# A change to a kernel

A Trainium2 kernel in Tile. Each change is traced through the code before it is run; then its result is given, and at the end why.

## The inputs

From the reference program:

~~~python
D_MODEL = 1024
BATCH = 1
SEQ = 256
DEPTH = 1
GRID_W = 64
D_MIX = D_MODEL
EPS = 1e-6
CONV_W = 256
CONV_K = 3
NA_HEADS = 4
NA_DH = 64
NA_W = NA_HEADS * NA_DH
NA_KH = 8
NA_KW = 16
GDN_HEADS = 4
GDN_DK = 128
GDN_DV = 128
GDN_W = GDN_HEADS * GDN_DV
GDN_CONV_K = 3
GDN_CHUNK = 64
GDN_QKV = 2 * GDN_HEADS * GDN_DK + GDN_W
IN_SPLITS = (CONV_W, CONV_W, CONV_W, NA_W, NA_W, NA_W, GDN_QKV, GDN_W, 2 * GDN_HEADS, 2 * GDN_HEADS)
D_IN = 3 * CONV_W + 3 * NA_W + GDN_QKV + GDN_W + 4 * GDN_HEADS
N_GROUPS = 4
EXPERTS_PER_GROUP = 8
N_EXPERTS = N_GROUPS * EXPERTS_PER_GROUP
TOP_K = 2
D_EXPERT = 512
MOE_BLOCK = 256
GLA_HEADS = 4
GLA_DK = 64
GLA_DV = 128
GLA_RANK = 16
GLA_TAU = 16.0
GLA_CHUNK = 64
MOBA_HEADS = 8
MOBA_HD = 64
MOBA_BLOCK = 256
MOBA_TOPK = 3
MOBA_QCHUNK = 64
ROPE_THETA = 10000.0
MIX_WIDTH = GLA_HEADS * GLA_DV + MOBA_HEADS * MOBA_HD
IN_WIDTH = sum(IN_SPLITS_2)
PEER_HEADS = 8
PEER_NKEYS = 128
PEER_N = PEER_NKEYS * PEER_NKEYS
PEER_QDIM = 256
def setup_inputs(seed=0):
    out = dict(first_inputs(seed))
    for name, value in second_inputs(seed + 1).items():
        if name != "x":
            out[name + "_2"] = value
    return out
def setup_inputs(seed=0):
    import zlib
    import numpy as np
    out = dict(_drawn_inputs(seed))
    spreads = {}
    factors = {'norm_mix_w': 4.188,
     'norm_ffn_w': 3.7,
     'na_rpb': 7.917,
     'gdn_a_log': 2.82,
     'gdn_norm_w': 8.0,
     'router_group_b': 8.0,
     'router_expert_b': 28.648,
     'norm1_w_2': 3.247,
     'gla_b_alpha_2': 3.115,
     'gla_out_norm_w_2': 6.069,
     'moba_q_norm_w_2': 8.0,
     'moba_k_norm_w_2': 8.0,
     'mix_scale_2': 16.398,
     'norm2_w_2': 64.0,
     'peer_w_query_2': 3.62,
     'peer_subkeys_2': 3.635,
     'peer_u_2': 4.283,
     'peer_v_2': 3.717}
    for name, (base, spread) in spreads.items():
        noise = np.random.default_rng([zlib.crc32(name.encode()), seed]).standard_normal(out[name].shape)
        drawn = base * np.exp(spread * noise) if base else spread * noise
        out[name] = __import__('jax').numpy.asarray(drawn.astype(out[name].dtype))
    for name, factor in factors.items():
        out[name] = (out[name] * factor).astype(out[name].dtype)
    return out
~~~

## The kernel

This version passes the check below. Parts that the changes do not touch are left out, as marked.

~~~python
from contextlib import ExitStack
import numpy as np
import concourse.bass as bass
import concourse.tile as tile
from concourse import mybir
F32 = mybir.dt.float32
F32R = mybir.dt.float32r
I32 = mybir.dt.int32
U32 = mybir.dt.uint32
U8 = mybir.dt.uint8
AF = mybir.ActivationFunctionType
OP = mybir.AluOpType
AX = mybir.AxisListType
T = 256
# ... lines 15 to 53 left out
def _constants():
    i = np.arange(128)
    p, c = i[:, None], i[None, :]
    same = (p // 64) == (c // 64)
# ... lines 58 to 70 left out
    half = 32
    inv = (10000.0 ** (-np.arange(half, dtype=np.float32) / np.float32(half))).astype(np.float32)
    ang = np.arange(T, dtype=np.float32)[:, None] * inv[None, :]
    cs = np.stack([np.cos(ang), np.sin(ang)], 1).astype(np.float32)
    cs = cs.reshape(2, 128, 2, half).transpose(1, 0, 2, 3)
# ... lines 76 to 155 left out
def tile_body(tc, A, out, dbg=None):
# ... lines 157 to 159 left out
    with ctx:
        cp = ctx.enter_context(tc.tile_pool(name="const", bufs=1))
        ring = ctx.enter_context(tc.tile_pool(name="ring", bufs=3))
        keep = ctx.enter_context(tc.tile_pool(name="keep", bufs=1))
        sm = ctx.enter_context(tc.tile_pool(name="small", bufs=2))
        rings, late = [ring], ExitStack()
        bigx = ctx.enter_context(ExitStack())
        psx = ctx.enter_context(ExitStack())
        psp = [psx.enter_context(tc.tile_pool(name="ps", bufs=8, space=bass.MemoryType.PSUM))]
        def bank():
            return psp[-1].tile([128, 512], F32, name="bank", tag="bank")
        def slot(src, n=0):
            t = rings[n].tile([128, 4096], F32, name="w", tag="w")
            nc.sync.dma_start(t, src)
            return t
        eload = []
        def expert_load():
            n = len(eload)
            if n < 96:
                eload.append(slot(A["exw"][n // 12, n % 12], (1, 0, 2, 2, 0, 0, 3, 3, 4)[n % 9]))
# ... lines 180 to 186 left out
        class Parts:
            def __init__(self, pool, views, lane, after):
                self.pool, self.views, self.lane, self.after = pool, views, lane, after
                self.parts, self.used = [], 0
            def split(self):
                n = len(self.parts)
                if n < len(self.views):
# ... lines 194 to 198 left out
                    self.parts.append(hl_)
                    self.after(n)
            def take(self):
                self.used += 1
                return self.parts[self.used - 1]
# ... lines 204 to 208 left out
        def show(name, ap):
            if dbg is not None and name in dbg:
# ... lines 211 to 216 left out
        def rsqrt(v, out_, n, tiles=None):
            run(rsqrt_ops(v, out_, n, tiles))
        def rsqrt_ops(v, out_, n, tiles=None):
            y, a = tiles or (sm.tile([128, n], F32, name="rs_y", tag=f"rs_y{n}"), sm.tile([128, n], F32, name="rs_a", tag=f"rs_a{n}"))
# ... lines 221 to 223 left out
            for it in range(3):
                o = out_ if it == 2 else y
                ops += [lambda: V.tensor_tensor(out=a, in0=y, in1=y, op=OP.mult),
                        lambda: V.scalar_tensor_tensor(out=a, in0=a, scalar=-0.5, in1=v, op0=OP.mult, op1=OP.mult),
                        lambda o=o: V.scalar_tensor_tensor(out=o, in0=a, scalar=1.5, in1=y, op0=OP.add, op1=OP.mult)]
            return ops
        def run(*lists):
            marks = sorted((((i + 0.5) / len(ops), n, i) for n, ops in enumerate(lists) for i in range(len(ops))))
            for _, n, i in marks:
                lists[n][i]()
        class Tiles:
            def __init__(self, tiles):
                self.free, self.used = tiles, []
            def __call__(self, *shape):
                t = v = self.free.pop(0)
                if shape:
                    d = " ".join("abc"[:len(shape)])
                    v = t.rearrange(f"p ({d}) -> p {d}", **dict(zip("abc", shape)))
                self.used.append((v, t))
                return v
            def put(self, *views):
                for v in views:
                    i = next(i for i, u in enumerate(self.used) if u[0] is v)
                    self.free.append(self.used.pop(i)[1])
        cm = cp.tile([128, len(_CN), 128], F32, name="cm")
        C = {n: cm[:, i, :] for i, n in enumerate(_CN)}
        ident = C["ident"]
        lev = cp.tile([128, 2, 128], U8, name="lev")
        crow = cp.tile([128, 768], F32, name="crow")
        ncols = cp.tile([128, 48], F32, name="ncols")
        nmixc, nffnc, n1c, n2c, mixc, fnc = (ncols[:, 8 * i:8 * i + 8] for i in range(6))
        x1 = keep.tile([128, 2, D], F32, name="x1")
        g2b = keep.tile([128, D], F32, name="g2b")
        colA = keep.tile([128, 4, 8], F32, name="colA")
        bcol = keep.tile([128, 32], F32, name="bcol")
        wr = keep.tile([128, 8, 36], F32, name="wr")
        rb = keep.tile([128, 36], F32, name="rb")
        rr2 = keep.tile([128, 2], F32, name="rr2")
        def half_square(src, t, i):
            if i == 0:
                sqs[t] = sm.tile([128, 2], F32, name="ss2", tag="ss2")
            S.activation(out=bank(), in_=src[:, t, i * 512:(i + 1) * 512], func=AF.Square, accum_out=sqs[t][:, i:i + 1])
        sqs = {}
        def row_rstd(src, t, done=False, rr=None):
            if not done:
                half_square(src, t, 0)
                half_square(src, t, 1)
            s2 = sqs.pop(t)
            ss = sm.tile([128, 1], F32, name="ss", tag="ss")
            V.tensor_tensor(out=ss, in0=s2[:, 0:1], in1=s2[:, 1:2], op=OP.add)
            V.tensor_scalar(ss, ss, 1.0 / D, EPS, op0=OP.mult, op1=OP.add)
            if rr is None:
                rr = sm.tile([128, 1], F32, name="rr", tag="rr")
            rsqrt(ss, rr, 1)
            return rr
        def transposed(src, t, dst, evac, ts=None):
            for q in range(2):
                pt = bank()
                for i in range(4):
                    k = 4 * q + i
                    PE.transpose(pt[:, i * 128:(i + 1) * 128], src[:, t if ts is None else ts, k * 128:(k + 1) * 128], ident)
                for i in range(4):
                    evac(4 * q + i, dst[:, 4 * q + i, t * 128:(t + 1) * 128], pt[:, i * 128:(i + 1) * 128])
        mid = ctx.enter_context(tc.tile_pool(name="mid", bufs=1, side="right"))
        xT2 = mid.tile([128, 8, T], F32, name="xT2")
        r = mid.tile([128, 2, D], F32, name="r")
        M = mid.tile([128, 2, 32], F32, name="M")
        gt = mid.tile([128, 2, 32], F32, name="gt")
        rank = mid.tile([128, 2, 32], F32, name="rank")
        cnt = mid.tile([128, 1], F32, name="cnt")
        cni = mid.tile([128, 1], I32, name="cni")
        rank2 = mid.tile([128, 2, 32], F32, name="rank2")
        Pm0 = mid.tile([128, 2, 4, 32], F32, name="Pm0")
        def places(Pm, g_, rk):
            for t in range(2):
                V.tensor_tensor(out=Pm[:, t], in0=rk[:, t, 4 * g_:4 * g_ + 4, None].to_broadcast([128, 4, 32]),
                                in1=crow[:, None, 0:32].to_broadcast([128, 4, 32]), op=OP.is_equal)
            return Pm
        def ev_ffn(k, o, i, act):
            if act:
# ... lines 304 to 317 stand in the diff
                    k = n * q + i
                    for t in range(2):
                        mm(px[:, i * 128:(i + 1) * 128], r[:, t, k * 128:(k + 1) * 128],
                           Pm[:, t].rearrange("p e r -> p (e r)"), start=(t == 0), stop=(t == 1))
                for i in range(n):
                    ev_ffn(n * q + i, xs[:, n * q + i], px[:, i * 128:(i + 1) * 128], q % 2)
            parts = [lambda q=q: part(q) for q in range(8 // n)]
            if n == 4:
                for f_ in parts:
                    f_()
                parts = []
            return xs, Pm, es, parts
        with ExitStack() as pa:
            if MANUAL_A:
                pa.enter_context(tc.manual_schedule(engines=MANUAL_A if isinstance(MANUAL_A, set) else None))
            P = pa.enter_context(tc.tile_pool(name="pa", bufs=1, side="right"))
            W = pa.enter_context(tc.tile_pool(name="paw", bufs=2, side="right"))
            ml = Tiles([P.tile([128, 512], F32, name=f"l{i}") for i in range(6)])
            borrowed = [P.tile([128, 512], F32, name=f"s{i}") for i in range(2)]
            parts, early = pa.enter_context(ExitStack()), ExitStack()
            XA = parts.enter_context(tc.tile_pool(name="pas", bufs=3, side="right"))
            HP = parts.enter_context(tc.tile_pool(name="pah", bufs=1, side="right"))
            MP = early.enter_context(tc.tile_pool(name="pam", bufs=1, side="right"))
            m2 = Tiles([MP.tile([128, 512], F32, name=f"m{i}") for i in range(MBUF)])
            m2.free += borrowed
            rings.append(bigx.enter_context(tc.tile_pool(name="ring2", bufs=1)))
            big = rings[1].tile([128, 4096], F32, name="w", tag="w")
            mb = Tiles([big[:, i * 512:(i + 1) * 512] for i in range(8)])
            DR = pa.enter_context(tc.tile_pool(name="pad", bufs=1, space=bass.MemoryType.DRAM))
            flat = lambda t: t.rearrange("p a b -> p (a b)")
            h4 = lambda t: t.rearrange("p (h s) -> p h s", h=4)
            zt = m2(4, 128)
            G.memset(zt, 0.0)
            xn = xT2
            hh = HP.tile([128, 8, T], F32R, name="hh")
            hl = HP.tile([128, 8, T], F32R, name="hl")
            nc.sync.dma_start(xn, A["xT"])
            nc.sync.dma_start(cm[:, :6], A["c_mats"][:, :6])
            cT = P.tile([128, 8], F32, name="cT")
            S.dma_start(cT, A["cT"])
            S.dma_start(bcol, A["bcol"])
            S.dma_start(ncols, A["ncols"])
            srcs = [("mod", 0, 0), ("mod", 1, 1), ("in", 0, 2), ("mod", 2, 0), ("mod", 3, 1), ("in", 2, 0), ("in", 6, 1), ("in", 3, 2), ("in", 4, 0),
                    ("modT", 0, 1), ("modT", 1, 2), ("mod", 4, 1), ("mod", 5, 2), ("mod", 6, 1), ("in", 5, 0), ("mod", 7, 2), ("modT", 2, 1), ("modT", 3, 2),
                    ("out", 0, 1), ("out", 1, 2)]
            aps = {"mod": lambda i: A["wada"][i // 4, i % 4], "in": lambda i: A["win"][i], "modT": lambda i: A["wadaT"][i], "out": lambda i: A["wout"][i]}
            slots = [ring.tile([128, 4096], F32, name="w", tag="w") for _ in range(3)]
            free, loaded, limit = {0, 1, 2}, {}, [8]
            def finish(*src):
                if src:
                    free.add(next(s for n, i, s in srcs if (n, i) == src))
                while len(loaded) < min(len(srcs), limit[0]) and srcs[len(loaded)][2] in free:
                    n, i, s = srcs[len(loaded)]
                    free.remove(s)
                    loaded[n, i] = slots[s]
                    nc.sync.dma_start(loaded[n, i], aps[n](i))
            finish()
            def take(n, i):
                return loaded[n, i]
            wab = P.tile([128, 8, 32], F32, name="wab")
            S.dma_start(wab, A["wab"])
            glog = P.tile([128, 16], F32, name="glog")
            S.dma_start(glog, vec("glog", 0, 16))
            cw = P.tile([128, 14, 3], F32, name="cw")
            S.dma_start(cw, A["convw"])
            th = W.tile([128, 8], F32, name="cth", bufs=1)
            S.activation(out=th, in_=cT, func=AF.Tanh, scale=0.5)
            V.scalar_tensor_tensor(out=th, in0=th, scalar=1.0, in1=cT, op0=OP.add, op1=OP.mult)
            cond = P.tile([128, 8, 32], F32, name="cond")
            V.tensor_scalar(cond, th[:, :, None].to_broadcast([128, 8, 32]), 0.5, None, op0=OP.mult)
            def mod_gate(ps, s):
                w = take("mod", 4 + s).rearrange("p (k j f) -> p k j f", k=2, j=4)
                for kk in range(2):
                    for j in range(4):
                        mm(ps[32 * j:32 * j + 32, :], cond[:, 2 * s + kk, :], w[:, kk, j, :],
                           start=(s == 0 and kk == 0), stop=(s == 3 and kk == 1))
                finish("mod", 4 + s)
            def mod_mix(ps, s):
                w = take("mod", s).rearrange("p (k j f) -> p k j f", k=4, j=4)
                for kk in range(4):
# ... lines 398 to 420 left out
            def block(i, q):
                def view():
                    if i == 1:
                        return (x1, r)[q // 2].rearrange("p a b -> p (a b)").rearrange("p (k f) -> p k f", k=8)[:, :, q % 2 * 128:q % 2 * 128 + 128]
                    w = take("out" if i > 6 else "in", i % 7).rearrange("p (k f) -> p k f", k=8)
# ... lines 426 to 434 left out
            def projF(o, mid=None):
                h, l = wp.take()
# ... lines 437 to 443 left out
                if wp.used < 5 or len(wp.parts) > 6:
# ... lines 445 to 485 left out
            wk = take("in", 0).rearrange("p (k f) -> p k f", k=8)
# ... lines 487 to 529 left out
            nab = {h: xT2[:, 2 * h:2 * h + 2] for h in range(4)}
# ... lines 531 to 578 left out
            def f_z(q):
                if q == 0:
                    cur["z"] = bank(), bank()
                w = take("in", 6).rearrange("p (k f) -> p k f", k=8)
# ... lines 583 to 612 left out
            def f_nv(t):
                if t == 0:
                    cur["nv"] = bank()
                    cur["nvw"] = [wp.take(), wp.take()]
# ... lines 617 to 642 left out
            def modT_ops():
                def prod(s, b):
                    w, f = take("modT", s).rearrange("p (b k) -> p b k", b=4)[:, b], 4 * s + b
# ... lines 646 to 649 left out
                def total(s, b):
                    w, f = take("modT", s).rearrange("p (b k) -> p b k", b=4)[:, b], 4 * s + b
# ... lines 652 to 720 left out
            ya = {(t, i): xT2[:, 4 * t + 2 * i:4 * t + 2 * i + 2] for t in range(2) for i in range(2)}
            def f_out(i):
                ps = bank(), bank()
                for c in range(2):
                    w = wp.take()
# ... lines 726 to 747 left out
            items = dict(n=two(f_nv), b=cb_, c=cc_, x=cx_, s=[lambda h=h: f_score(h) for h in range(4)], t=[lambda h=h: f_pt(h) for h in range(4)],
                         v=two(f_pv), g=[lambda i=i: f_gate(i) for i in range(4)], r=[lambda i=i: f_grow(i) for i in range(4)], m=[lambda: x_mod(2)] * 6, e=[expert_load] * 2,
# ... lines 750 to 957 left out
            def products(o, l_, r_, td, l, parts):
# ... lines 959 to 961 left out
                else:
                    for ih in halves(td[1], l):
                        k, m, n = (ih[p] for p in parts)
# ... lines 965 to 1047 left out
            for step in range(4):
                for g_ in gens:
                    next(g_)
# ... lines 1051 to 1093 left out
            for t in (1, 0):
                G.tensor_tensor(out=x1[:, t], in0=x1[:, t], in1=xT2[:, 4 * t:4 * t + 4].rearrange("p a b -> p (a b)"), op=OP.add)
            early.close()
            rings.append(late.enter_context(tc.tile_pool(name="ring3", bufs=2)))
            for _ in range(4):
                expert_load()
# ... lines 1100 to 1112 left out
            def rows(t):
                transposed(x1, t, xT2, ev_col)
# ... lines 1115 to 1117 left out
            def logits(t):
                for k in range(8):
                    mm(lgp[:, t * 36:(t + 1) * 36], xT2[:, k, t * 128:(t + 1) * 128], wr[:, k, :], start=(k == 0), stop=(k == 7))
# ... lines 1121 to 1168 left out
            def rank_counts():
# ... lines 1170 to 1173 left out
                V.scalar_tensor_tensor(out=rank, in0=pk[:, 0:64].rearrange("p (t e) -> p t e", t=2), scalar=1.0, in1=M, op0=OP.add, op1=OP.mult)
                places(Pm0, 0, rank)
                first = gather(0, rank, Pm0)
# ... lines 1177 to 1179 left out
                mm(pk[:, 64:96], C["ones"], M[:, 1], start=False, stop=True)
                V.tensor_reduce(out=cnt, in_=pk[:, 64:96], axis=AX.X, op=OP.max)
                V.tensor_scalar(cnt, cnt, -1.0, None, op0=OP.add)
                V.tensor_copy(cni, cnt)
                V.tensor_scalar(cni, cni, 5, None, op0=OP.arith_shift_right)
                V.tensor_copy(rank2, rank)
                return first
            ps = bank(), bank()
            for c in (2, 3):
                w = wp.take()
                for t in range(2):
                    out_products(ps[t], t, c, w, c == 2, c == 3)
                wp.split()
            for t in range(2):
                out_done(t, 0, ps[t])
            ws = [wp.take() for _ in range(2)]
            wp.split()
            for t in range(2):
                ps = bank()
                for c in (2, 3):
                    out_products(ps, t, c, ws[c - 2], c == 2, c == 3)
                out_done(t, 1, ps)
                if t == 0:
                    rows(0)
                    norms(0)
            logits(0)
            parts.close()
            rings.append(late.enter_context(tc.tile_pool(name="ring4", bufs=2)))
            for _ in range(2):
                expert_load()
            rows(1)
            norms(1)
            logits(1)
            keep_warm(KW[0])
            gates = route()
            nxt = rank_counts()
            gates()
            show("x1", x1)
            show("gt", gt)
        qx = ctx.enter_context(ExitStack())
        Q = qx.enter_context(tc.tile_pool(name="q", bufs=1, side="right"))
        wgr = Q.tile([128, 8, 16], F32, name="wgr")
        wal = Q.tile([16, 256], F32, name="wal")
        bal = Q.tile([128, 256], F32, name="bal")
        glw = Q.tile([128, 128], F32, name="glw")
        rope = Q.tile([128, 2, 2, 32], F32, name="rope")
        qkw = Q.tile([128, 2, 64], F32, name="qkw")
        tab = Q.tile([128, 2, 2, 2, 64], F32, name="tab")
        def mixer2_constants():
            G.dma_start(wgr, A["wgr"])
            G.dma_start(wal, A["walpha"])
            G.dma_start(bal, brow("balpha"))
            G.dma_start(glw, brow("glaw"))
            G.dma_start(rope, A["c_rope"])
            G.dma_start(qkw[:, 0], brow("qw"))
            G.dma_start(qkw[:, 1], brow("kw"))
            G.tensor_scalar(glw, glw, 0.5, None, op0=OP.mult)
            for z in range(2):
                for t in range(2):
                    for hf in range(2):
                        G.tensor_tensor(out=tab[:, t, z, 0, hf * 32:(hf + 1) * 32], in0=rope[:, t, 0], in1=qkw[:, z, hf * 32:(hf + 1) * 32], op=OP.mult)
                        G.tensor_tensor(out=tab[:, t, z, 1, hf * 32:(hf + 1) * 32], in0=rope[:, t, 1], in1=qkw[:, z, (1 - hf) * 32:(2 - hf) * 32], op=OP.mult)
                    G.tensor_scalar(tab[:, t, z, 1, 0:32], tab[:, t, z, 1, 0:32], -1.0, None, op0=OP.mult)
                if z == 0:
                    G.tensor_scalar(tab[:, :, 0], tab[:, :, 0], 0.125, None, op0=OP.mult)
        wsrc = [("win2", i) for i in (3, 4, 0, 1, 5, 2)] + [("wout2", 0), ("wout2", 1)] + [("wq", i) for i in range(4)]
        wload = {}
        def weight_load(n=1):
            for _ in range(n):
                if len(wload) < len(wsrc):
                    n_, i_ = wsrc[len(wload)]
                    wload[n_, i_] = ring.tile([128, 4096], F32, name="w", tag="w")
                    nc.sync.dma_start(wload[n_, i_], A[n_][i_])
        def weights(n_, i_):
            return wload[n_, i_].rearrange("p (k f) -> p k f", k=8)
        with ExitStack() as pb:
            if MANUAL_B:
                pb.enter_context(tc.manual_schedule(engines=MANUAL_B if isinstance(MANUAL_B, set) else None))
            P = pb.enter_context(tc.tile_pool(name="pb", bufs=1, side="right"))
            W = pb.enter_context(tc.tile_pool(name="pbw", bufs=2, side="right"))
            rings.append(late.enter_context(tc.tile_pool(name="ring5", bufs=1)))
            expert_load()
            mixer2_constants()
            def gate_rows(Pm, es):
                pt = bank()
                for t in range(2):
                    pg = W.tile([128, 4, 32], F32, name="pg", tag="pg")
                    V.tensor_tensor(out=pg, in0=Pm[:, t], in1=gt[:, t, es, None].to_broadcast([128, 4, 32]), op=OP.mult)
                    PE.transpose(pt[:, t * 128:(t + 1) * 128], pg.rearrange("p e r -> p (e r)"), ident)
# ... lines 1269 to 1275 stand in the diff
                        parts.pop(0)()
                    w = take(k).rearrange("p (z j f) -> p z j f", z=2, j=4)
                    for z, hp_ in ((0, h1), (1, h3)):
# ... lines 1279 to 1284 stand in the diff
                S.activation(out=hs, in_=h1, func=AF.Tanh, scale=0.5)
                V.scalar_tensor_tensor(out=hs, in0=hs, scalar=1.0, in1=h1, op0=OP.add, op1=OP.mult)
                V.tensor_tensor(out=hs, in0=hs, in1=h3, op=OP.mult)
                pt = bank()
                for i in range(4):
                    PE.transpose(pt[:, i * 128:(i + 1) * 128], hs[:, i * 128:(i + 1) * 128], ident)
                hT_ = W.tile([128, 4, 128], F32, name="hT_", tag="hT_", bufs=1)
                S.copy(hT_.rearrange("p c s -> p (c s)"), pt)
                ys = W.tile([128, D], F32, name="ys", tag="ys", bufs=1)
                for q in range(4):
                    w = take(8 + q).rearrange("p (j c f) -> p j c f", j=4, c=4)
                    if between:
                        between(q)
                    yp, fs = bank(), slice(q * 256, (q + 1) * 256)
                    for c in range(4):
                        for j in range(4):
                            mm(yp[32 * j:32 * j + 32, :256], hT_[:, c, 32 * j:32 * j + 32], w[:, j, c, :], start=(c == 0), stop=(c == 3))
                    done()
                    V.tensor_tensor(out=ys[:, fs], in0=yp[:, :256], in1=g2b[:, fs], op=OP.mult)
                    pc_ = bank().rearrange("p (t f) -> p t f", t=2)
                    for t in range(2):
# ... lines 1306 to 1322 stand in the diff
            for z, col in ((0, fnc), (1, n1c)):
                G.tensor_tensor(out=fn2[:, z], in0=fnc, in1=col, op=OP.mult)
            hf = [slice(0, 512), slice(512, 1024)]
            nr_ = {}
            def diagonals():
                w = rings[3].tile([128, 4096], F32, name="w", tag="w").rearrange("p (n z f) -> p n z f", n=2, z=2)
                nr_["rows"], nr_["nws"] = w[:, 0], w[:, 1]
                for z in range(2):
                    for k in range(8):
                        S.activation(out=nr_["rows"][:, z, k * 128:(k + 1) * 128], in_=ident, func=AF.Copy, scale=fn2[:, z, k:k + 1])
            def norm_rows(z, i):
                pt = bank()
                mm(pt, C["ones"], nr_["rows"][:, z, hf[i]])
                S.copy(nr_["nws"][:, z, hf[i]], pt)
            def rows(i):
                for t in range(2):
                    V.tensor_tensor(out=nr_["rows"][:, t, hf[i]], in0=x1[:, t, hf[i]], in1=nr_["nws"][:, 1, hf[i]], op=OP.mult)
            def squares(i):
                for t in range(2):
                    sq = bank()
                    S.activation(out=sq, in_=x1[:, t, hf[i]], func=AF.Square, accum_out=ssq[:, i, t, 0:1])
                    V.tensor_tensor_reduce(out=sq, in0=sq, in1=nr_["nws"][:, 0, hf[i]], scale=1.0, scalar=0.0,
                                           op0=OP.mult, op1=OP.add, accum_out=ssq[:, i, t, 1:2])
            def last_parts(q):
                if q == 0:
                    diagonals()
                if q < 2:
                    norm_rows(q, 0)
                    norm_rows(q, 1)
                elif q == 3:
                    rows(0)
                    squares(0)
            xs2 = rings[1].tile([128, 2, 8, T], F32R, name="xs2", tag="w")
            xh, xl = xs2[:, 0], xs2[:, 1]
            def columns(i, lows):
                for t in range(2):
                    pt = bank()
                    for k in range(4):
                        PE.transpose(pt[:, k * 128:(k + 1) * 128], nr_["rows"][:, t, (4 * i + k) * 128:(4 * i + k + 1) * 128], ident)
                    pv_ = pt.rearrange("p (k s) -> p k s", k=4)
                    o = (slice(None), slice(4 * i, 4 * i + 4), tok[t])
                    S.copy(xh[o], pv_)
                    lows.append(lambda o=o, pv_=pv_: low(V, xl[o], pv_, xh[o]))
            def all_columns():
                lows = []
                columns(0, lows)
                rows(1)
# ... lines 1370 to 1390 stand in the diff
        with ExitStack() as pcx_:
            if MANUAL_C:
                pcx_.enter_context(tc.manual_schedule(engines=MANUAL_C if isinstance(MANUAL_C, set) else None))
            P = pcx_.enter_context(tc.tile_pool(name="pc", bufs=1))
            W = pcx_.enter_context(tc.tile_pool(name="pcw", bufs=2))
            MT = pcx_.enter_context(tc.tile_pool(name="pcm", bufs=PCM))
            def m2(name, *shape):
                t = MT.tile([128, 512], F32, name=name, tag="m")
                if not shape:
                    return t
                d = " ".join("abc"[:len(shape)])
                n = int(np.prod(shape))
                return t[:, :n].rearrange(f"p ({d}) -> p {d}", **dict(zip("abc", shape)))
            flat = lambda a: a.rearrange("p a b -> p (a b)")
            eb = P.tile([128, 2, T], F32, name="eb")
            qd = P.tile([128, 2, T], F32, name="qd")
            ki = P.tile([128, 2, T], F32, name="ki")
            kst = P.tile([128, 2, T], F32, name="kst")
            gv = P.tile([128, 2, 512], F32, name="gv")
            zg = P.tile([128, 2, 512], F32, name="zg")
            mv = P.tile([128, 2, 512], F32, name="mv")
            ks = P.tile([128, 2, 2, 128], F32, name="ks")
            St = P.tile([128, 3, 2, 128], F32, name="St")
            qkT = xT2.rearrange("p (z i) s -> p z i s", z=2)
            grT = P.tile([16, T], F32, name="grT")
            XC = pcx_.enter_context(tc.tile_pool(name="pcs", bufs=4))
            order = [("win2", i, q) for i in (3, 4, 0, 1, 5, 2) for q in range(4)]
            order += [("wout2", i, q) for h in ((2, 3), (0, 1)) for i in range(2) for q in h]
            uses = {}
            def block(m, i, q):
                def view():
                    w = weights(m, i)
                    return w[:, :, q * 128:(q + 1) * 128] if (m, i) == ("win2", 0) else w[:, 2 * q:2 * q + 2]
                return view
            def after(n):
                uses[order[n][:2]] = uses.get(order[n][:2], 0) + 1
                if uses[order[n][:2]] == 4:
                    weight_load()
            wp = Parts(XC, [block(*b) for b in order], lambda n: G if SPE[n] == "G" else V, after)
            x2 = lambda k, c: (xh[:, k, c], xl[:, k, c])
            def proj(i, mid=None):
                ps = [bank(), bank()]
                for q in range(4):
                    h, l = wp.take()
                    for t in range(2):
                        for k in range(2):
                            products3(ps[t], x2(2 * q + k, tok[t]), (h[:, k], l[:, k]), q + k == 0, q + k == 4)
                    if mid and q == 1:
                        mid()
                    wp.split()
                return ps
            fnw = [m2("fnw") for _ in range(2)]
            for i in range(2):
                o = A["row"].offset + _ROW["fnw"][0] + 512 * i
                S.dma_start(fnw[i], bass.AP(tensor=A["row"].tensor, offset=o, ap=[[0, 128], [1, 512]]))
            for _ in range(2):
                wp.split()
            run([lambda: V.tensor_tensor(out=ssq[:, 2], in0=ssq[:, 0], in1=ssq[:, 1], op=OP.add),
                 lambda: V.tensor_scalar(ssq[:, 2], ssq[:, 2], 1.0 / D, None, op0=OP.mult),
                 lambda: V.tensor_scalar(ssq[:, 3, :, 0], ssq[:, 2, :, 0], EPS, None, op0=OP.add),
                 lambda: V.scalar_tensor_tensor(out=ssq[:, 3, :, 1], in0=ssq[:, 3, :, 0], scalar=EPS, in1=ssq[:, 2, :, 1], op0=OP.mult, op1=OP.add)]
                + rsqrt_ops(ssq[:, 3].rearrange("p a b -> p (a b)"), rsd.rearrange("p a b -> p (a b)"), 4))
            for _ in range(2):
                wp.split()
            rs1 = rsd[:, :, 1]
            rs2, rsh = (P.tile([128, 2], F32, name=n) for n in ("rs2", "rsh"))
            V.tensor_tensor(out=rs2, in0=rs1, in1=rs1, op=OP.mult)
            V.tensor_scalar(rsh, rs1, 0.5, None, op0=OP.mult)
            rsb = g2b[:, :T]
            def rotated(z, ps):
                om = W.tile([128, 2, 8], F32, name="om3", tag="om3")
                pv_ = [p_.rearrange("p (h e) -> p h e", h=8) for p_ in ps]
                for t in range(2):
                    sq = m2("sq2", 8, 64)
                    S.activation(out=sq, in_=pv_[t], func=AF.Square)
                    V.tensor_reduce(out=om[:, t], in_=sq, axis=AX.X, op=OP.add)
                V.tensor_tensor(out=om, in0=om, in1=rs2[:, :, None].to_broadcast([128, 2, 8]), op=OP.mult)
                V.tensor_scalar(om, om, 1.0 / 64.0, EPS, op0=OP.mult, op1=OP.add)
                orr = W.tile([128, 2, 8], F32, name="orr3", tag="orr3")
                rsqrt(om.rearrange("p t h -> p (t h)"), orr.rearrange("p t h -> p (t h)"), 16)
# ... lines 1471 to 1528 left out
            for z in range(2):
                ps = bank()
                for j in range(2):
                    h, l = wp.take()
# ... lines 1533 to 1692 left out
            def out2(i, n):
                ch = [wp.take(), wp.take()]
# ... lines 1695 to 1713 left out
            def query_half(z, t):
                w = weights("wq", 0)
                ps = bank()
                for k in range(8):
                    mm(ps[:, :128], w[:, k, z * 128:(z + 1) * 128], xT2[:, k, t * 128:(t + 1) * 128], start=(k == 0), stop=(k == 7))
# ... lines 1719 to 1725 left out
            transposed(x1, 0, xT2, ev_n2)
            query_half(0, 0)
            transposed(x1, 1, xT2, ev_n2)
# ... lines 1729 to 1738 left out
        with ExitStack() as pd:
            if MANUAL_D:
                pd.enter_context(tc.manual_schedule(engines=MANUAL_D if isinstance(MANUAL_D, set) else None))
            psp.append(pd.enter_context(tc.tile_pool(name="psb", bufs=4, space=bass.MemoryType.PSUM)))
# ... lines 1743 to 1763 left out
            def query(z):
# ... lines 1765 to 1776 left out
                for k in range(8):
                    mm(ps[:, :T], w[:, k, (z % 4) * 128:(z % 4 + 1) * 128], xT2[:, k], start=(k == 0), stop=(k == 7))
# ... lines 1779 to 1873 left out
            class TensorDots:
# ... lines 1875 to 1883 left out
                def dot(self, c):
                    po = bank()
                    for k in range(8):
                        mm(po[:, :128], uT[:, c % 2, k], xT2[:, k, self.cols[c][1] * 128:self.cols[c][1] * 128 + 128], start=(k == 0), stop=(k == 7))
# ... lines 1888 to 1894 left out
                def take(self, lo, hi):
# ... lines 1896 to 1901 left out
            def spread_weights(a, g_, st, exp=True):
# ... lines 1903 to 1906 left out
                def mult(late=False):
                    wt = W.tile([128, 2, 4], F32, name="wt", tag="wt")
                    V.tensor_tensor(out=wt, in0=a, in1=g_, op=OP.mult)
# ... lines 1910 to 2052 left out
            done = [0]
            def scores(n):
                while done[0] <= n:
                    z = done[0]
# ... lines 2057 to 2062 left out
                    done[0] += 1
# ... lines 2064 to 2128 left out
            st[1].td.take(4, 8)
# ... lines 2130 to 2166 left out
            st[2].td.take(0, 8 - PD2)
# ... lines 2168 to 2197 left out
            td3.take(0, N3 + N2)
# ... lines 2199 to 2242 left out
~~~

## The check

Each version is built for the chip and then run in the instruction-level simulator with its race detector on. The run must end, and the outputs must be finite and agree with the reference within bounds. A version can fail by a data race, a semaphore race, a deadlock, NaN or inf, wrong values, a read of memory that it has not written, or a refusal by the build. The simulator fills memory that was never written with NaN and refuses most reads of bytes that still belong to an earlier tile. Tile gives a tile its slot at its first write; tiles of one tag take their slots in the order in which the code first writes them, while other ready work may be reordered; a deadlock over slots is found when the kernel is built.

## Change 1, to the kernel above

~~~diff
--- before.py
+++ after.py
@@ -304,14 +304,15 @@
                 S.activation(out=o, in_=i, func=AF.Identity, scale=colA[:, 2, k:k + 1], bias=colA[:, 3, k:k + 1])
             else:
                 V.tensor_scalar(o, i, colA[:, 2, k:k + 1], colA[:, 3, k:k + 1], op0=OP.mult, op1=OP.add)
-        def gather(g_, rk, Pm=None, pool=None):
+        def gather(g_, rk, Pm=None, pool=None, half=None):
             es = slice(4 * g_, 4 * g_ + 4)
             n = 4
             if Pm is None:
                 Pm = places(pool.tile([128, 2, 4, 32], F32, name="Pm", tag="Pm"), g_, rk)
             else:
                 n = 2
-            xs = xT2[:, :, g_ % 2 * 128:g_ % 2 * 128 + 128]
+            half = g_ % 2 if half is None else half
+            xs = xT2[:, :, half * 128:half * 128 + 128]
             def part(q):
                 px = bank()
                 for i in range(n):
@@ -1269,7 +1270,7 @@
                 PgT = W.tile([128, T], F32, name="PgT", tag="PgT")
                 S.copy(PgT, pt[:, :T])
                 return PgT
-            def group(xs, Pm, es, parts, take, done, ahead, between=None):
+            def group(xs, Pm, es, parts, take, done, ahead, between=None, within=None):
                 h1, h3 = bank(), bank()
                 for k in range(8):
                     while len(parts) > max(0, 2 - k // 2):
@@ -1279,6 +1280,8 @@
                         for j in range(4):
                             mm(hp_[32 * j:32 * j + 32, :], xs[:, k, 32 * j:32 * j + 32], w[:, z, j, :], start=(k == 0), stop=(k == 7))
                     done()
+                    if within and k == 3:
+                        within()
                 PgT = gate_rows(Pm, es)
                 nxt = ahead()
                 hs = W.tile([128, 512], F32, name="hs", tag="hs", bufs=1)
@@ -1306,17 +1309,16 @@
                         mm(pc_[:, t], PgT[:, t * 128:(t + 1) * 128], ys[:, fs])
                     V.tensor_tensor(out=x1[:, :, fs], in0=x1[:, :, fs], in1=pc_, op=OP.add)
                 return nxt
-            def overflow(after):
+            def overflow():
+                w = rings[3].tile([128, 4096], F32, name="w", tag="w")
                 with tc.If(nr > 0):
                     with tc.For_i(0, nr, 1):
                         V.tensor_scalar(rank2, rank2, -32.0, None, op0=OP.add)
                         for q in range(8):
                             def take(k):
-                                w = rings[2].tile([128, 4096], F32, name="w", tag="w")
                                 nc.sync.dma_start(w, A["exw"][q, k])
                                 return w
-                            group(*gather(q, rank2, pool=W), take, lambda: None, lambda: None)
-                        after()
+                            group(*gather(q, rank2, Pm0, places(Pm0, q, rank2), 0), take, lambda: None, lambda: None)
             ssq = Q.tile([128, 4, 2, 2], F32, name="ssq")
             rsd = Q.tile([128, 2, 2], F32, name="rsd")
             fn2 = Q.tile([128, 2, 8], F32, name="fn2")
@@ -1370,21 +1372,16 @@
                 columns(1, lows)
                 for f_ in lows:
                     f_()
-            def again():
-                rows(0)
-                squares(0)
-                all_columns()
             wgh, wgl = (Q.tile([128, 8, 16], F32R, name=n) for n in ("wgh", "wgl"))
             nr = nc.values_load(cni[0:1, 0:1], min_val=0, max_val=7)
             for g_ in range(8):
                 if g_ == 7:
                     S.copy(wgh, wgr)
                     low(V, wgl, wgr, wgh)
-                nxt = group(*nxt, lambda k: eload[12 * g_ + k], expert_load, lambda: gather(g_ + 1, rank, pool=W) if g_ < 7 else None, last_parts if g_ == 7 else None)
+                nxt = group(*nxt, lambda k: eload[12 * g_ + k], expert_load, lambda: gather(g_ + 1, rank, pool=W) if g_ < 7 else None, *((last_parts, overflow) if g_ == 7 else ()))
             weight_load(1)
             keep_warm(KW[1])
             all_columns()
-            overflow(again)
             squares(1)
             weight_load(2)
             late.close()
~~~

### Trace

1. The hunks, in order.
- `gather` gains a fifth parameter `half`; `xs` is the `xT2` column half chosen by `half`, default `g_ % 2`.
- `group` gains `within`, called after `done()` at `k == 3`, between the matmuls into banks `h1`, `h3` (pool `ps`, tag `bank`, 8 slots).
- `overflow` loses `after`; one tile `w` of `rings[3]` (ring4, tag `w`, 2 slots) is made before `tc.If`; the inner call becomes `gather(q, rank2, Pm0, places(Pm0, q, rank2), 0)`.
- `again` and the call `overflow(again)` go; group 7 receives `last_parts, overflow`.

2. Arguments of the inner `gather`. Positions give `Pm=Pm0`, `pool=places(...)`, `half=0`. Python evaluates `places` first, so `Pm0` is rewritten from `rank2` for group `q`. `Pm` is not None, so `pool` is unused, `n = 2`, and four `parts` come back unrun. The loop `while len(parts) > max(0, 2 - k // 2)` pops two parts at k=0 (chunks 0 to 3), one at k=2 (chunks 4, 5), one at k=4 (chunks 6, 7). Each chunk `xs[:, k]` is written before its matmul. `Pm0` was last used by group 0's `gate_rows`, long finished in trace order. `gate_rows(Pm, es)` of inner group q reads `Pm0` before `places` of q+1 is traced. This is consistent.

3. Does the overflow clobber group 7's `xs`? Group 7 uses half `7 % 2 = 1`, columns 128:256; the overflow uses columns 0:128, last read by group 6's matmuls. `ahead` returns None for `g_ == 7`, so nothing else fills half 0. Group 7's `Pm` is a `W` tile of tag `Pm`, and the overflow allocates no tile of that tag any more. Group 7's operands survive.

4. Accumulation across the block. At the call, `h1` and `h3` hold partial sums for k=0 to 3; k=4 to 7 follow with `start=False`. The Trainium skill, page "PSUM — Partial Sum Buffer", states that a first matmul clears written-bits only in its own bank and quadrants. `h1` and `h3` are live until the reads `in1=h1` and `in1=h3`, so they keep two banks and the inner tiles draw from the other six. The inner group holds its own `h1`, `h3`, plus short-lived `px`, `pt`, `yp`, `pc_`, each released after one evacuation. Four long-lived plus one or two short-lived tiles fit in 8.

5. Removal of `again`. The overflow adds into `x1` by `V.tensor_tensor(out=x1[:, :, fs], ...)`. It now comes before `last_parts`, which runs in `between(q)`; `rows(0)` and `squares(0)` at q=3 read `x1[:, t, 0:512]` after the overflow and after group 7's q=0, 1 updates. `all_columns` and `squares(1)` come later still. No recomputation is needed. `nr` is loaded before the group loop, and `overflow` reads it at call time.

6. The slots of ring4. `expert_load` places load n in ring `(1, 0, 2, 2, 0, 0, 3, 3, 4)[n % 9]`; the rings list is ring, ring2, ring3, ring4, ring5, with 3, 1, 2, 2, 1 slots, total 9, which matches the period. How many loads precede phase B? The item `e=[expert_load] * 2` gives 2, then 4, then 2, then one `expert_load()` in phase B: 9, if each `e` item runs once (the item scheduling lines are left out). The order agrees with pool creation: ring3 opens before n=2, ring4 before n=6, ring5 before n=8. So the loads run nine ahead and fill every slot.

7. Group 7 by hand. Each `take` is followed by one `done()`. Before group 7, 84 `done()` calls give 93 loads (n=0 to 92). At k=0, 1, 2 the loads n=93, 94, 95 are issued; later calls do nothing since `n < 96` fails. Ring4 takes n with n % 9 in {6, 7}: 78, 79, 87, 88, then 96, which does not exist. Group 7 reads `eload[84 + k]`: k=3 reads n=87, k=4 reads n=88. At the `within()` call after k=3, every reader of 87 is traced, so one ring4 slot is releasable before the block. Tile 88 holds the other slot until k=4, after the block. The tile `w` needs one slot, and 87's is it. Had the call stood at k=2, both slots would wait on matmuls behind the block; at k=3 no cycle forms. The old ring, `rings[2]`, holds n=92 and 93, read after the block, which is why it could not serve.

8. `diagonals()` also takes a `rings[3]` tile, at q=0 of group 7's second half. Order of first writes in the tag: 87, 88, overflow `w`, diagonals tile. By then 88 is released (k=4) and `w` is released after the block. A slot is free on either path.

9. Reuse of the single `w` inside the loop. Each `take(k)` issues `nc.sync.dma_start(w, A["exw"][q, k])` onto the same tile, read by matmuls in between. Tile tracks write-after-read on the tile, so DMA k+1 waits for the matmuls of k, and these wait for DMA k's completion. The SP-issued load into SBUF is a plain fp32 copy of the same shape as in `slot`. Nothing reads `w` outside the `If`, so a skipped block leaves no unwritten read.

10. Single-slot tags inside the block. `hs`, `hT_`, `ys` have `bufs=1`. Group 6's tiles are fully read before group 7 starts, and group 7's own are first written after the block. `PgT` and `pg` likewise: group 7's `gate_rows` follows the k loop. No tile of these tags is live across the block, so the inner groups get their slots.

11. Instructions beside the block. The `If` is scheduled as a unit and, inside phase B's `manual_schedule`, keeps its place, so the work traced before it in phase B must be issued without help from what follows. Loads 93, 94, 95 go to rings 2, 0, 0 and replace 84, 85, 86 in count (84 % 9 = 3 is ring3; 85, 86 are ring): their readers are k=0, 1, 2, all before the block. `weight_load(1)` comes after group 7. On TensorE the neighbours are k=3 and k=4 matmuls into the same banks, which the Trainium skill, page "TensorE: Matmul & The Clock Gate", says complete in program order.

12. Space. One `rings[3]` tile in existing slots, and no new tag: no growth in SBUF or PSUM.

13. Weighing. No printed line yields a race, a slot cycle, a stale read or a wrong sum. The riskiest new access is the write of `w` in ring4 inside the `If` while tile 88 is live; it is closed by the condition `if within and k == 3`, which comes after the last read of `eload[87]`. Next is the open accumulation in `h1`, `h3` across the block, closed by their later reads keeping the banks. Left uncertain: how the builder treats a tile made outside a conditional and first written inside it, on which the Trainium skill does not say anything. The version is expected to pass.

Verdict before the run: it passes the check (chance of passing: 66 in 100).

### Result

The version deadlocked.

~~~text
DeadlockException: Deadlock detected!
Tile bank_3951 (needed by I-3933, BassTileConditionalBlock from kernel.py::1314) is waiting for a slot of tag 'bank' (without tag= or offset=, a tile's tag is its name) of pool 'ps' (bufs=8); only 2 of that tag's slots are held (by bank_3892, bank_3893), but this control-flow block can't start until as many are free as its body uses.
If the tiles on a line above must be live at the same time, raise bufs= for their tag or give some of them another tag.
  line 2236, in kernel: with tile.TileContext(nc) as tc:
~~~

## Trying a fix

The message says that the conditional block I-3933 cannot start: `bank_3951` of pool `ps`, `bufs=8`, needs a slot while `bank_3892` and `bank_3893` hold two, likely group 7's `h1` and `h3`. One overflow group calls `bank()` 16 times: 2 for `h1`, `h3`, 4 in `part`, 2 for the transposes, 8 for `yp` and `pc_`. Over eight groups that is 128 tiles, and the block wants more than the six slots left. The call at `k == 3` set it off, since `h1` and `h3` are released only after the block. Step 4 counted live tiles, not the block's reservation. The repair can bound the body's banks. Four outer tiles do: two for `h1`, `h3`, two alternating. Moving the call would meet live ring, `hT_` or `PgT` tiles. One column of each outer tile, `w` included, is written beforehand.

~~~diff
--- before.py
+++ after.py
@@ -1310,6 +1310,17 @@
                     V.tensor_tensor(out=x1[:, :, fs], in0=x1[:, :, fs], in1=pc_, op=OP.add)
                 return nxt
+            class Held:
+                def __init__(self):
+                    self.tiles, self.n = [bank() for _ in range(4)], 0
+                    for b in self.tiles:
+                        V.memset(b[:, 0:1], 0.0)
+                def tile(self, *args, **kw):
+                    i = self.n % 16
+                    self.n += 1
+                    return self.tiles[i if i < 2 else 2 + i % 2]
             def overflow():
                 w = rings[3].tile([128, 4096], F32, name="w", tag="w")
+                V.memset(w[:, 0:1], 0.0)
+                psp.append(Held())
                 with tc.If(nr > 0):
                     with tc.For_i(0, nr, 1):
@@ -1320,4 +1331,5 @@
                                 return w
                             group(*gather(q, rank2, Pm0, places(Pm0, q, rank2), 0), take, lambda: None, lambda: None)
+                psp.pop()
             ssq = Q.tile([128, 4, 2, 2], F32, name="ssq")
             rsd = Q.tile([128, 2, 2], F32, name="rsd")
~~~

The body makes no `bank` tile of its own any more; four outer tiles plus `h1`, `h3` take six of eight slots. The 16-call cycle keeps the inner `h1`, `h3` apart from the alternating pair, whose earlier contents are always evacuated before reuse. SBUF and PSUM do not grow. The risk left is another slot reservation of the block, on `w`, `PgT` or `pg`, that this deadlock hid, or tracking of reused tiles across the loop. A pass is more likely than not. Chance of passing: 72 in 100.

The patched version passed the check.

The pass confirms that the block can start while `h1` and `h3` are held, once its body makes no `bank` tile. The patch cures the fault and keeps the call at `k == 3`; it was not run on a chip. Inside an overflow group, every result after the inner `h1`, `h3` now alternates over two banks. The inputs' value of `nr` is not printed, so the pass shows that the block can be scheduled, not that its body ran. No run tested the `memset` lines or the count of four alone, so neither is proven necessary.

## Why change 1 failed

The rule that decides the case comes from the message: a control-flow block starts only when as many slots of a tag are free as its body uses. How the builder counts that use is not printed; the runs show only that six free slots were too few for the body's own tiles. Before the change, `overflow(again)` followed `all_columns()`, where no `bank` tile had to outlive the block.

On a chip. The build stops while the instructions are being ordered, so no program exists and nothing reaches a chip.

The trace in hindsight. Step 4 went wrong: "Four long-lived plus one or two short-lived tiles fit in 8." It assumed, unchecked, that tiles inside a conditional take slots one at a time as straight-line code does, so that peak liveness decides. The printed code gave the signs: one tag `bank` serves both the outer `h1`, `h3` and the body, and the outer pair is last read behind the block. The patched version makes step 4's kind of count hold by fixing the body's banks beforehand.

Step 10 applied the right test to `hs`, `hT_`, `ys`, `PgT` and `pg` ("No tile of these tags is live across the block"), but `bank`, which fails it, got only step 4's count of live tiles. Step 11 treated the `If` as a unit, yet checked only loads and matmul order. Step 13's closure, "their later reads keeping the banks", is the very hold that blocks entry, so its claim that no printed line yields "a slot cycle" was false for the tag `bank`. The ring counts of steps 6, 7 and 11 recount correctly.

To carry over. When a `tc.If` block is moved into the middle of other work, list every pool tag its body allocates from and check whether a tile of that tag is written before the block and last read after it. The slots left free at entry must cover the slots that the body uses for its own tiles of that tag and for outer tiles first written inside it; outer tiles that it uses and that are written before the block already hold theirs. That is not the number of tiles it makes, since the kernel before the change passes with 118 `bank` tiles in a body served by eight slots. A count of peak liveness can also fall short of it.
